# A change to a kernel

A Trainium2 kernel in Tile. Each change is traced through the code before it is run; then its result is given, and at the end why.

## The inputs

From the reference program:

~~~python
D_MODEL = 2048
BATCH = 1
SEQ = 256
DEPTH = 2
ALPHA = (2 * DEPTH) ** 0.25
BETA = (8 * DEPTH) ** -0.25
LN_EPS = 1e-5
RMS_EPS = 1e-6
ROPE_THETA = 10000.0
MLA_HEADS = 8
MLA_Q_RANK = 448
MLA_KV_RANK = 128
MLA_NOPE = 128
MLA_ROPE = 64
MLA_V = 128
Q_BLOCK = 128
RWKV_HEADS = 16
RWKV_HEAD = 64
RWKV_DIM = RWKV_HEADS * RWKV_HEAD
DECAY_LORA = 64
AAA_LORA = 64
GATE_LORA = 160
RWKV_GN_EPS = 64e-5
GDN_QK_HEADS = 4
GDN_V_HEADS = 8
GDN_DK = 128
GDN_DV = 128
GDN_CONV = 4
CHUNK = 64
RET_HEADS = 8
RET_DK = 64
RET_DV = 128
FFN_DIM = 5632
FFN_CONV = 3
MLA_COLS = MLA_Q_RANK + MLA_KV_RANK + MLA_ROPE
RWKV_COLS = 3 * RWKV_DIM + DECAY_LORA + AAA_LORA + GATE_LORA
EVEN_IN = MLA_COLS + RWKV_COLS
EVEN_OUT = MLA_HEADS * MLA_V + RWKV_DIM
GDN_COLS = 2 * GDN_QK_HEADS * GDN_DK + 2 * GDN_V_HEADS * GDN_DV + 2 * GDN_V_HEADS
RET_COLS = 2 * RET_HEADS * RET_DK + 2 * RET_HEADS * RET_DV
ODD_IN = GDN_COLS + RET_COLS
ODD_OUT = GDN_V_HEADS * GDN_DV + RET_HEADS * RET_DV
~~~

The reference program's inputs, by name, type and shape:

~~~text
x: float32 [1, 256, 2048]
positions: int32 [1, 256]
l0_w_in: float32 [2048, 4000]
l0_q_norm: float32 [448]
l0_w_uq: float32 [448, 1536]
l0_kv_norm: float32 [128]
l0_w_ukv: float32 [128, 2048]
l0_rwkv_mu: float32 [3360]
l0_rwkv_w0: float32 [1024]
l0_rwkv_w2: float32 [64, 1024]
l0_rwkv_a0: float32 [1024]
l0_rwkv_a2: float32 [64, 1024]
l0_rwkv_g2: float32 [160, 1024]
l0_rwkv_k_k: float32 [1024]
l0_rwkv_k_a: float32 [1024]
l0_rwkv_r_k: float32 [16, 64]
l0_rwkv_gn_w: float32 [1024]
l0_rwkv_gn_b: float32 [1024]
l0_w_out: float32 [2048, 2048]
l0_ln1_g: float32 [2048]
l0_ln1_b: float32 [2048]
l0_ffn_w_gate: float32 [2048, 5632]
l0_ffn_w_val: float32 [2048, 5632]
l0_ffn_conv_w: float32 [3, 5632]
l0_ffn_conv_b: float32 [5632]
l0_ffn_w_down: float32 [5632, 2048]
l0_ln2_g: float32 [2048]
l0_ln2_b: float32 [2048]
l1_w_in: float32 [2048, 6160]
l1_gdn_conv_w: float32 [4, 2048]
l1_gdn_A_log: float32 [8]
l1_gdn_dt_bias: float32 [8]
l1_gdn_norm: float32 [128]
l1_ret_gn_w: float32 [1024]
l1_ret_gn_b: float32 [1024]
l1_w_out: float32 [2048, 2048]
l1_ln1_g: float32 [2048]
l1_ln1_b: float32 [2048]
l1_ffn_w_gate: float32 [2048, 5632]
l1_ffn_w_val: float32 [2048, 5632]
l1_ffn_conv_w: float32 [3, 5632]
l1_ffn_conv_b: float32 [5632]
l1_ffn_w_down: float32 [5632, 2048]
l1_ln2_g: float32 [2048]
l1_ln2_b: float32 [2048]
~~~

## The kernel

This version passes the check below. Parts that the changes do not touch are left out, as marked.

~~~python
import math
from contextlib import ExitStack
import numpy as np
import concourse.bass as bass
import concourse.tile as tile
from concourse import mybir
F32 = mybir.dt.float32
F32R = mybir.dt.float32r
I32 = mybir.dt.int32
AF = mybir.ActivationFunctionType
ALU = mybir.AluOpType
AX = mybir.AxisListType
P = 128
T = 256
D = 2048
KT = D // P
# ... lines 17 to 76 left out
    for i, (w, kt, key) in enumerate(order):
# ... lines 78 to 83 left out
        for i, kt in uses:
# ... lines 85 to 126 left out
def _const_arrays():
# ... lines 128 to 151 left out
    inv = 10000.0 ** (-np.arange(0, 64, 2, dtype=np.float64) / 64.0)
    c["inv"] = inv[r % 32][:, None]
# ... lines 154 to 163 left out
def ret_decay():
    h = np.arange(8, dtype=np.float64)
# ... lines 166 to 175 left out
class Stream:
    HALF = CHUNK_BLOCKS // 2
    def __init__(self, k, name, dram):
        self.k, self.name, self.dram, self.order = k, name, dram, []
    def take(self, w, kt, key, n=1):
# ... lines 181 to 183 left out
        for q in range(n):
            self.order.append((w, kt, key if n == 1 else (key[0], key[1] + q)))
        if r == 0:
            self.raw = k.wpool.tile([P, CHUNK_BLOCKS * P], F32, name=f"wr_{self.name}_{c}", tag="wr", bufs=k.NWR)
            nc.sync.dma_start(self.raw, self.dram[c])
        g, r = divmod(r, self.HALF)
        assert r + n <= self.HALF
        if r == 0:
            raw = self.raw[:, g * self.HALF * P:(g + 1) * self.HALF * P]
            self.hi = k.wpool.tile([P, self.HALF * P], F32R, name=f"wh_{self.name}_{c}_{g}", tag="wh", bufs=k.NWS)
            self.lo = k.wpool.tile([P, self.HALF * P], F32R, name=f"wl_{self.name}_{c}_{g}", tag="wl", bufs=k.NWS)
# ... lines 195 to 198 left out
class K:
    def __init__(self, nc, tc, dram, out, taps=None):
        self.nc, self.tc, self.dram, self.out, self.taps = nc, tc, dram, out, taps or {}
# ... lines 202 to 204 left out
    def setup(self, ctx):
        nc, tc = self.nc, self.tc
        self.wpool = ctx.enter_context(tc.tile_pool(name="wpool", bufs=1))
        self.cpool = ctx.enter_context(tc.tile_pool(name="cpool", bufs=1))
        self.xpool = ctx.enter_context(tc.tile_pool(name="xpool", bufs=1))
        self.streams = {n: Stream(self, n, self.dram["w_" + n]) for n in PHASES}
        cb = self.cpool.tile([P, CCOLS], F32, name="cb")
        pb = self.cpool.tile([P, PCOLS], F32, name="pb")
        self.cb, self.pb = cb, pb
        xall = self.xpool.tile([P, KT, T], F32, name="xf")
# ... lines 215 to 226 stand in the diff
            self.nc.gpsimd.dma_start(self.taps[name][1], l.bitcast(F32))
    def c(self, name):
        o, n = COFF[name]
        return self.cb[:, o:o + n]
    def p(self, name, i=0, n=1):
        o = POFF[name] + i
        return self.pb[:, o:o + n]
# ... lines 234 to 236 left out
    def bank(self, tag, name):
        return self.psum.tile([P, 512], F32, name=name, tag=tag, bufs=self.banks[tag])
    def phase(self, ctx, name, **banks):
        self.banks = banks
        self.psum = ctx.enter_context(self.tc.tile_pool(name=f"psum_{name}", bufs=1, space=bass.MemoryType.PSUM,
# ... lines 242 to 250 left out
    BANKS0 = dict(mm=2, sm=2, c0=2, c1=2)
    BANKS1 = dict(mm=2, sm=2, c0=2, c1=2)
    def mac(self, out, hi, lo, xh, xl, first, last):
        mm = self.nc.tensor.matmul
        mm(out, hi, xh, start=first, stop=False)
        mm(out, lo, xh, start=False, stop=False)
        mm(out, hi, xl, start=False, stop=last)
# ... lines 258 to 263 stand in the diff
                self.mac(o, hi[r], lo[r], xh[kt][r], xl[kt][r], kt == kts[0], kt == kts[-1])
    def rsqrt(self, pool, s, n, name, ch=0):
        v = self.nc.vector
        h = pool.tile([P, n], F32, name=f"{name}_h", tag=f"rsh{n}_{ch}", bufs=2)
        v.tensor_scalar(h, s, -0.5, None, ALU.mult)
        return self.rsqrt_half(pool, h, n, name, ch)
    def rsqrt_half(self, pool, h, n, name, ch=0):
        v = self.nc.vector
        y = pool.tile([P, n], F32, name=f"{name}_y", tag=f"rsy{n}_{ch}", bufs=4)
        sh = pool.tile([P, n], I32, name=f"{name}_s", tag=f"rss{n}_{ch}", bufs=2)
        t = pool.tile([P, n], F32, name=f"{name}_t", tag=f"rst{n}_{ch}", bufs=2)
        v.tensor_scalar(sh, h.bitcast(I32), 1, None, ALU.logical_shift_right)
        v.tensor_scalar(y.bitcast(I32), sh, -1.0, float(0x5F3759DF + 0x40000000 - 0x00400000), ALU.mult, ALU.add)
        for _ in range(3):
            v.tensor_tensor(t, y, y, ALU.mult)
# ... lines 279 to 290 stand in the diff
        if i == 0:
            self.lnq = [q]
        elif i == 1:
            nc.gpsimd.tensor_tensor(self.accE, self.xf[0], e, ALU.add)
            nc.vector.tensor_tensor(self.accQ, self.lnq[0], q, ALU.add)
            self.lnq = []
        elif i < KT - self.LN_TAIL:
            nc.gpsimd.tensor_tensor(self.accE, self.accE, e, ALU.add)
            nc.vector.tensor_tensor(self.accQ, self.accQ, q, ALU.add)
        else:
            self.lnq.append(q)
# ... lines 302 to 309 stand in the diff
        st = []
        for j, parts in enumerate(([self.accE] + self.xf[KT - self.LN_TAIL:], [self.accQ] + self.lnq)):
            o = self.bank(bank, f"lnst{j}_{name}")
            st.append(o[:, :2])
            for n, a in enumerate(parts):
                for cc in range(2):
                    nc.tensor.matmul(o[:, cc:cc + 1], a[:, cc * P:cc * P + P], mean1, start=n == 0 and cc == 0,
                                     stop=n == len(parts) - 1, skip_group_check=True)
        mean = pool.tile([P, 2], F32, name=f"lnmean_{name}", tag="lnmean", bufs=1)
        var = pool.tile([P, 2], F32, name=f"lnvar_{name}", tag="lnvar", bufs=1)
        nm = pool.tile([P, 2], F32, name=f"lnnm_{name}", tag="lnnm", bufs=1)
        v.tensor_copy(mean, st[0])
        v.scalar_tensor_tensor(var, mean, -1.0, mean, ALU.mult, ALU.mult)
        v.scalar_tensor_tensor(var, var, LN_EPS, st[1], ALU.add, ALU.add)
# ... lines 324 to 347 stand in the diff
        st = self.streams[f"f{l}"]
        with ExitStack() as ctx:
            self.phase(ctx, f"f{l}", mm=4, sm=2)
            hp = ctx.enter_context(tc.tile_pool(name=f"hid{l}", bufs=1))
            tp = ctx.enter_context(tc.tile_pool(name=f"ftmp{l}", bufs=2))
            hh, hl = [], []
            ps = {}
            for grp in ffn_groups(l):
                outs = []
                for (w, c) in grp:
# ... lines 358 to 363 stand in the diff
                for (w, c) in grp:
                    if not w.endswith("val"):
                        continue
                    g, u = ps.pop((w.replace("val", "gate"), c)), ps.pop((w, c))
                    a = tp.tile([P, T], F32, name=f"fa{l}_{c}", tag="fa")
                    s = tp.tile([P, T], F32, name=f"fs{l}_{c}", tag="fs")
                    m = tp.tile([P, T], F32, name=f"fm{l}_{c}", tag="fm")
                    cw = f"l{l}_cw"
                    nc.scalar.activation(a, g, AF.Identity, bias=self.p(f"l{l}_cb", c), scale=self.p(cw, 2 * FT + c))
# ... lines 373 to 376 left out
                    h1 = hp.tile([P, T], F32R, name=f"hh{l}_{c}")
                    h2 = hp.tile([P, T], F32R, name=f"hl{l}_{c}")
                    self.split(m, h1, h2)
# ... lines 380 to 393 stand in the diff
            pi = rp.tile([P, T], self.dram["positions"].dtype, name="rp_i")
            nc.scalar.dma_start(pi, self.dram["positions"].partition_broadcast(P))
            ang = rp.tile([P, T], F32, name="rp_a")
            v.tensor_copy(ang, pi)
            v.tensor_scalar(ang, ang, self.c("inv"), None, ALU.mult)
            two_pi = 2.0 * math.pi
            h1 = 6.28125
            h2 = math.floor((two_pi - h1) * 2.0 ** 21) / 2.0 ** 21
            h3 = two_pi - h1 - h2
            magic = 12582912.0
            tabs = []
            for nm, ph in (("cos", 0.25), ("sin", 0.0)):
                n = rp.tile([P, T], F32, name=f"rp_n{nm}")
                m = rp.tile([P, T], F32, name=f"rp_m{nm}")
                t = pool.tile([P, T], F32, name=f"rope_{nm}")
                v.tensor_scalar(n, ang, 1.0 / two_pi, ph, ALU.mult, ALU.add)
                v.tensor_scalar(m, n, magic, None, ALU.add)
                v.tensor_scalar(n, m, -magic, None, ALU.add)
                v.scalar_tensor_tensor(m, n, -h1, ang, ALU.mult, ALU.add)
                v.scalar_tensor_tensor(m, n, -h2, m, ALU.mult, ALU.add)
                v.scalar_tensor_tensor(m, n, -h3, m, ALU.mult, ALU.add)
                if ph:
                    v.tensor_scalar(m, m, math.pi / 2.0, None, ALU.add)
                v.tensor_scalar(m, m, 3.1415925, -3.1415925, ALU.min, ALU.max)
                nc.scalar.activation(t, m, AF.Sin)
                tabs.append(t)
        self.cos, self.sin = tabs
    def rope(self, pool, src, name, out):
        nc = self.nc
        ps = self.bank("sm", f"rot_{name}")
        nc.tensor.matmul(ps[:, :T], self.c("rot"), src, start=True, stop=True)
        a = pool.tile([P, T], F32, name=f"ropea_{name}", tag="ropea", bufs=1)
        nc.gpsimd.tensor_tensor(a, src, self.cos, ALU.mult)
        nc.vector.tensor_tensor(out, ps[:, :T], self.sin, ALU.mult)
        nc.gpsimd.tensor_tensor(out, out, a, ALU.add)
    QW = 1056
    def tri_persist(self, pool, n):
        v = self.nc.vector
        self.tri_slots = []
        for i in range(n):
# ... lines 434 to 437 left out
            self.tri_slots.append((xt, x64))
        self.tri_n = 0
    def tri_inv(self, pool, nt, name, bank):
        nc, v, g = self.nc, self.nc.vector, self.nc.gpsimd
        mm = nc.tensor.matmul
# ... lines 443 to 446 left out
        for i, r in enumerate(blk):
# ... lines 448 to 461 left out
        eng = getattr(nc, self.ELIM)
        for s in range(1, 15):
            n = 15 - s
            tmp = pool.tile([16, 2, 8, 8], F32, name=f"te_{name}_{s}", tag="te", bufs=2)
            t4 = tmp.rearrange("p k a b -> p k (a b)")[:, :, :s * n].rearrange("p k (c t) -> p k c t", c=s)
            z = qk[:, :, 0:512].rearrange("p k (c t) -> p k c t", t=32)
            col = z[:, :, 0:s, s:s + 1].broadcast_to([16, 2, s, n])
            row = qk[:, :, 32 * s + s + 1:32 * s + 16].unsqueeze(2).broadcast_to([16, 2, s, n])
            dst = z[:, :, 0:s, s + 1:16]
            eng.tensor_tensor(t4, col, row, ALU.mult)
            eng.tensor_tensor(dst, dst, t4, ALU.add)
# ... lines 473 to 480 left out
        for i, r in enumerate(blk):
# ... lines 482 to 485 left out
        def step(nm, n, ops):
            ps = bank(f"tps_{name}_{nm}")
# ... lines 488 to 494 left out
        v.tensor_tensor(vv, o, self.c("lev16x").unsqueeze(1).broadcast_to([P, 4, 32]), ALU.mult)
# ... lines 496 to 526 left out
    ELIM = "gpsimd"
    def run_rolling(self, make, n, lag, before=None, side=(), after=None):
        live, started, side = [], 0, list(side)
        since, step = lag, 0
        while live or started < n or side:
            if started < n and len(live) < 2 and since >= lag:
                if before:
                    before(started)
                live.append((started, make(started)))
# ... lines 536 to 538 left out
            for item in list(live):
                with self.tc.high_priority(self.HP):
                    done = next(item[1], self) is self
# ... lines 542 to 546 left out
            if side and step > self.SIDE0 and (step % self.SIDE_EVERY == 0 or not live):
                try:
                    next(side[0])
                except StopIteration:
                    side.pop(0)
    def out_part(self, l, kts, last=False):
        st = self.streams[f"m{l}"]
        oh = {k: self.o[k][0] for k in kts}
        ol = {k: self.o[k][1] for k in kts}
        for g in out_groups():
            outs = [self.bank("mm", f"pso{l}_{kts[0]}_{c}")[:, :T] for c in g]
            self.proj(st, f"l{l}_w_out", g, kts, oh, ol, outs)
            for c, o in zip(g, outs):
                with self.tc.high_priority(self.HP if last else 0):
# ... lines 561 to 567 stand in the diff
        self.o[kt] = hl
        return hl
    def mixer0(self):
        tc = self.tc
        with ExitStack() as ctx:
            self.phase(ctx, "m0", **self.BANKS0)
            self.op = ctx.enter_context(tc.tile_pool(name="op0", bufs=1))
# ... lines 575 to 584 stand in the diff
        nc.gpsimd.memset(m[:, 0:1], 0.0)
        nc.scalar.activation(m[:, 1:], ps, AF.Copy, scale=self.p("mu", i))
        o = pool.tile([P, T], F32, name=f"sh_{name}", tag=tag or f"sh_{name}", bufs=3 if tag else 1)
        nc.vector.scalar_tensor_tensor(o, ps, self.mu1[:, i:i + 1], m[:, :T], ALU.mult, ALU.add)
        return o
    def mixer0_heads(self, st):
        nc, tc = self.nc, self.tc
        v, mm = nc.vector, nc.tensor.matmul
        ident = self.c("ident")
        with ExitStack() as ctx:
            kp = ctx.enter_context(tc.tile_pool(name="kp0", bufs=1))
            rp = ctx.enter_context(tc.tile_pool(name="rw0", bufs=2))
            mp = ctx.enter_context(tc.tile_pool(name="mla", bufs=1))
            self.mu1 = kp.tile([P, 27], F32, name="mu1")
            v.tensor_scalar(self.mu1, self.p("mu", 0, 27), -1.0, 1.0, ALU.mult, ALU.add)
            w0h = kp.tile([P, 16], F32, name="w0h")
            v.tensor_scalar(w0h, self.p("w0", 0, 16), 0.5, None, ALU.mult)
            kah = kp.tile([P, 8], F32, name="kah")
            v.tensor_scalar(kah, self.p("k_a", 0, 8), 0.5, None, ALU.mult)
            ka1 = kp.tile([P, 8], F32, name="ka1")
# ... lines 605 to 614 left out
            def w_in(key, out):
                self.proj(st, "l0_w_in", [key], range(KT), self.xh, self.xl, [out])
            def pair_proj(j, ps=None):
                r = []
                for n, kind in enumerate("rkv"):
                    o = ps if ps is not None and kind == "r" else self.bank("mm", f"ps{kind}{j}")[:, :T]
                    if o is not ps:
                        w_in((kind, j), o)
                    r.append(self.shift(kp, o, 8 * n + j, f"{kind}{j}", tag=f"sh_{kind}"))
                return r
            def mla_setup(d):
                stat = self.bank("sm", "mla_stat")
                one1 = self.c("ones")[:, :1]
                cqh, cql = [], []
                for i in range(4):
# ... lines 630 to 632 left out
                    t = mp.tile([P, T], F32, name=f"cq{i}", tag="cq", bufs=1)
                    sq = mp.tile([P, T], F32, name=f"cqs{i}", tag="cqs", bufs=1)
                    nc.scalar.activation(t[:n], o[:n], AF.Copy, scale=self.p("q_norm", i)[:n])
                    nc.scalar.activation(sq[:n], o[:n], AF.Square)
                    h = mp.tile([P, T], F32R, name=f"cqh{i}")
                    l = mp.tile([P, T], F32R, name=f"cql{i}")
                    self.split(t[:n], h[:n], l[:n])
                    cqh.append(h)
                    cql.append(l)
                    for cc in range(2):
                        mm(stat[:, cc:cc + 1], sq[:n, cc * P:cc * P + P], one1[:n], start=i == 0 and cc == 0, stop=i == 3,
                           skip_group_check=True)
                    if i == 3:
                        kraw = mp.tile([P, T], F32, name="kpe_raw", tag="ropeb", bufs=1)
                        nc.scalar.activation(kraw[64:], o[64:], AF.Copy)
                ms = mp.tile([P, 4], F32, name="mla_ms")
                v.tensor_scalar(ms[:, :2], stat[:, :2], 1.0 / 448.0, RMS_EPS, ALU.mult, ALU.add)
                kb = self.bank("sm", "kpe_ps")
                mm(kb[:, :T], self.c("sel")[64:], kraw[64:], start=True, stop=True)
                mm(kb[:, T:], self.c("rotsel")[64:], kraw[64:], start=True, stop=True)
                kpe = mp.tile([P, T], F32, name="kpe")
                kpt = mp.tile([P, T], F32, name="kpt", tag="cq", bufs=1)
                v.tensor_tensor(kpe, kb[:, :T], self.cos, ALU.mult)
                v.tensor_tensor(kpt, kb[:, T:], self.sin, ALU.mult)
# ... lines 657 to 660 left out
                ckv = mp.tile([P, T], F32, name="ckv", tag="cq", bufs=1)
                sqk = mp.tile([P, T], F32, name="ckvs", tag="cqs", bufs=1)
                statk = self.bank("sm", "mla_statk")
                nc.scalar.activation(ckv, o, AF.Copy, scale=self.p("kv_norm"))
# ... lines 665 to 668 left out
                rs = self.rsqrt(mp, ms, 4, "mla")
                qs = mp.tile([P, 2], F32, name="mla_qs")
                nqs = mp.tile([P, 2], F32, name="mla_nqs")
                v.tensor_scalar(qs, rs[:, :2], 192.0 ** -0.5, None, ALU.mult)
                v.tensor_scalar(nqs, qs, -1.0, None, ALU.mult)
                bc = self.bank("sm", "mla_bc")
                for cc in range(2):
                    mm(bc[:, cc * P:cc * P + P], rs[:, 2 + cc:3 + cc].broadcast_to([P, P]), ident, start=True, stop=True)
                v.tensor_tensor(ckv, ckv, bc[:, :T], ALU.mult)
                kvh = mp.tile([P, T], F32R, name="ckvh")
                kvl = mp.tile([P, T], F32R, name="ckvl")
                self.split(ckv, kvh, kvl)
                smask = mp.tile([P, 384], I32, name="cmask")
                nc.sync.dma_start(smask, self.dram["cmask"])
                sms = []
                for i in range(2):
                    sm = mp.tile([P, 384], F32, name=f"smk{i}")
                    nc.gpsimd.memset(sm, -1e30)
                    sms.append(sm)
                d.update(cqh=cqh, cql=cql, kvh=kvh, kvl=kvl, qs=qs, nqs=nqs, kpe=kpe, smask=smask, sms=sms)
                yield
            def mla_pair(i, d):
                cqh, cql, kvh, kvl = d["cqh"], d["cql"], d["kvh"], d["kvl"]
                qn, kn = [], []
                for h in (2 * i, 2 * i + 1):
                    o = self.bank("mm", f"psq{h}")[:, :T]
                    self.proj(st, "l0_w_uq", [("n", h)], range(4), cqh, cql, [o], rows={3: 64})
                    t = mp.tile([P, T], F32, name=f"qn{h}", tag=f"qn{h % 2}", bufs=1)
                    nc.scalar.activation(t, o, AF.Copy)
                    qn.append(t)
                o = self.bank("mm", f"psp{i}")[:, :T]
                self.proj(st, "l0_w_uq", [("p", i)], range(4), cqh, cql, [o], rows={3: 64})
                raw = mp.tile([P, T], F32, name=f"qpraw{i}", tag="ropeb", bufs=1)
                nc.scalar.activation(raw, o, AF.Copy)
                qp = mp.tile([P, T], F32, name=f"qp{i}", tag="qp", bufs=1)
                self.rope(mp, raw, f"qp{i}", qp)
                for h in (2 * i, 2 * i + 1):
                    o = self.bank("mm", f"psk{h}")[:, :T]
                    self.proj(st, "l0_w_ukv", [("k", h)], range(1), [kvh], [kvl], [o])
                    t = mp.tile([P, T], F32, name=f"kn{h}", tag=f"kn{h % 2}", bufs=1)
                    nc.scalar.activation(t, o, AF.Copy)
                    kn.append(t)
                hi, lo = st.take("l0_w_ukv", 0, ("v", 2 * i), 2)
                vt = []
                for cc in range(2):
# ... lines 714 to 716 left out
                    t = mp.tile([P, T], F32, name=f"vtm{i}{cc}", tag=f"vtm{cc}", bufs=1)
                    nc.scalar.activation(t, o, AF.Copy)
                    vt.append(t)
                yield
                for m in range(2):
# ... lines 722 to 729 left out
                    sm = d["sms"][m]
# ... lines 731 to 740 left out
                    for b, s in enumerate(cuts):
                        nc.scalar.activation(pr[:, s], sm[:, s], AF.Exp, bias=nb[:, b:b + 1],
                                             scale=d["qs"][:, b:b + 1], accum_out=su[:, b:b + 1])
# ... lines 744 to 747 left out
                    tp = self.bank("sm", f"pst{h}")
# ... lines 749 to 762 left out
            def pair_mix(j, rkv):
                r_, k_, v_ = rkv
                def bank(nm):
                    return self.bank(f"c{j % self.NCH}", nm)
                def tl(nm, shape=None, bufs=2):
                    return rp.tile(shape or [P, T], F32, name=f"{nm}{j}", tag=nm, bufs=bufs)
# ... lines 769 to 808 left out
                b0, kt, t3 = tl("rb0", bufs=1), tl("rkt", bufs=1), tl("rt3")
# ... lines 810 to 820 left out
                for src, dst, sc in ((b0, NB4, True), (kt, KA4, False)):
                    for h in range(2):
                        rr = slice(64 * h, 64 * h + 64)
                        pb = bank(f"rbig{j}{h}{int(sc)}")
# ... lines 825 to 828 left out
                        pb3 = pb.rearrange("p (c x) -> p c x", c=2)
                        if sc:
                            for cc in range(2):
                                nc.scalar.activation(d3[:, cc, :], pb3[:, cc, :], AF.Copy,
                                                     scale=ga[:, 2 * cc + h:2 * cc + h + 1])
# ... lines 834 to 838 left out
                for q, src in enumerate((v_[:, :P], v_[:, P:], kt[:, :P], b0[:, :P])):
                    nc.tensor.transpose(ptk[:, q * P:q * P + P], src, ident)
                tk = tl("rtk", [P, 4, P])
                nc.scalar.activation(tk[:, :3], ptk[:, :384].rearrange("p (a t) -> p a t", a=3), AF.Copy)
                for h in range(2):
                    nc.scalar.activation(tk[:, 3, 64 * h:64 * h + 64], ptk[:, 384 + 64 * h:448 + 64 * h], AF.Copy,
                                         scale=ga[:, h:h + 1])
                yield
                xt = None
                for xt in self.tri_inv(rp, NB[:, :, 0, :], f"r{j}", bank):
# ... lines 849 to 853 left out
                for cc in range(2):
# ... lines 855 to 867 left out
                    us.append(u)
                    yield
                    if cc == 0:
# ... lines 871 to 873 left out
                        for h in range(2):
                            nc.scalar.activation(ST[hh(h), hh(h)], pS[hh(h), hh(h)], AF.Copy, scale=cw[hh(h)])
# ... lines 876 to 886 left out
                self.group_norm(rp, py[:, :T].rearrange("p (g n) -> p g n", g=4), y3, 64, 64e-5, f"r{j}")
                pT = bank(f"ryt{j}")
                for cc in range(2):
                    nc.tensor.transpose(pT[:, cc * P:cc * P + P], y[:, cc * P:cc * P + P], ident)
                yt = y
                nc.scalar.activation(yt, pT[:, :T], AF.Identity, bias=self.p("gn_b", j), scale=self.p("gn_w", j))
# ... lines 893 to 896 left out
                nc.gpsimd.tensor_tensor(bv, bv, yt, ALU.add)
                v.tensor_tensor(bv, bv, g, ALU.mult)
                oh, ol = self.out_tile(0, 8 + j, j % 4)
                self.split(bv, oh, ol)
                self.tap_split(f"o0_{8 + j}", oh, ol)
                yield
            ps = [self.bank("mm" if i < 2 else "sm", f"psA{i}")[:, :T] for i in range(4)]
            self.proj(st, "l0_w_in", [("lora", 0), ("lora", 1), ("lora", 2), ("r", 0)], range(KT), self.xh, self.xl, ps)
            lora = [self.shift(kp, ps[i], 24 + i, f"lora{i}") for i in range(3)]
            nc.scalar.activation(lora[0][:64], lora[0][:64], AF.Tanh)
            for i in (1, 2):
                nc.scalar.activation(lora[i], lora[i], AF.Tanh, scale=0.5)
                v.tensor_scalar(lora[i], lora[i], 0.5, 0.5, ALU.mult, ALU.add)
            pj = [pair_proj(0, ps[3]), pair_proj(1)]
            def before(j):
                if j + 2 < 8:
                    pj.append(pair_proj(j + 2))
# ... lines 914 to 917 left out
            side = [mla_setup(d)] + [mla_pair(i, d) for i in range(4)]
            self.run_rolling(lambda j: pair_mix(j, pj[j]), 8, self.LAG0, before, side, after)
            self.out_part(0, [12, 13])
    def group_norm(self, pool, src, dst, n, eps, name):
# ... lines 922 to 926 left out
        v.tensor_reduce(mean, src, AX.X, ALU.add)
        v.tensor_scalar(mean, mean, -1.0 / n, None, ALU.mult)
        v.tensor_tensor(yc, src, mean.unsqueeze(2).broadcast_to([P, 4, n]), ALU.add)
        nc.scalar.activation(sq, yc, AF.Square)
        v.tensor_reduce(var, sq, AX.X, ALU.add)
        v.tensor_scalar(var, var, 1.0 / n, eps, ALU.mult, ALU.add)
        rs = self.rsqrt(pool, var, 4, f"gn_{name}")
        v.tensor_tensor(dst, yc, rs.unsqueeze(2).broadcast_to([P, 4, n]), ALU.mult)
    def rope_setup(self, pool):
        self.rope_tables(self.cpool, None) if not hasattr(self, "cos") else None
    def conv_silu(self, pool, ps, i, out, name):
        nc, v = self.nc, self.nc.vector
        c = pool.tile([P, T], F32, name=f"cv_{name}", tag="cv", bufs=1)
        th = pool.tile([P, T], F32, name=f"cvt_{name}", tag="cvt", bufs=2)
        nc.scalar.activation(c, ps, AF.Copy, scale=self.p("gcw", 48 + i))
        for d in (1, 2, 3):
            v.scalar_tensor_tensor(c[:, d:], ps[:, :T - d], self.p("gcw", 16 * (3 - d) + i), c[:, d:], ALU.mult, ALU.add)
        nc.scalar.activation(th, c, AF.Tanh, scale=0.5)
        c, th = (a.rearrange("p (c t) -> p c t", c=2) for a in (c, th))
        v.scalar_tensor_tensor(out, th, 1.0, c, ALU.add, ALU.mult)
    def silu2(self, pool, ps, out, name):
        th = pool.tile([P, T], F32, name=f"cvt_{name}", tag="cvt", bufs=2)
        self.nc.scalar.activation(th, ps, AF.Tanh, scale=0.5)
        self.nc.vector.scalar_tensor_tensor(out, th, 1.0, ps, ALU.add, ALU.mult)
    def mixer1(self):
        with ExitStack() as ctx:
            self.phase(ctx, "m1", **self.BANKS1)
            self.op = ctx.enter_context(self.tc.tile_pool(name="op1", bufs=1))
# ... lines 955 to 964 stand in the diff
        nc.scalar.dma_start(wab, self.dram["ab_w"])
        whl = kp.tile([P, KT, 32], F32R, name="wab_hl")
        w3 = wab.rearrange("p (k c) -> p k c", c=16)
        nc.scalar.activation(whl[:, :, :16], w3, AF.Copy)
        nc.gpsimd.tensor_tensor(whl[:, :, 16:], w3, whl[:, :, :16].bitcast(F32), ALU.subtract)
        pw = self.bank("sm", "ps_abw")
        for kt in range(KT):
            mm(pw[:16, :T], whl[:, kt, :16], self.xl[kt], start=kt == 0, stop=False, skip_group_check=True)
            mm(pw[:32, :T], whl[:, kt], self.xh[kt], start=kt == 0, stop=kt == KT - 1, skip_group_check=True)
        ab = kp.tile([32, T], F32, name="ab_hl")
        nc.scalar.activation(ab, pw[:32, :T], AF.Copy)
        ps = self.bank("sm", "ps_ab")
        for cc in range(2):
            nc.tensor.transpose(ps[:, 32 * cc:32 * cc + 32], ab[:, cc * P:cc * P + P], self.c("ident")[:32, :32])
# ... lines 979 to 986 left out
        nc.scalar.activation(beta, p3[:, :, :8], AF.Tanh, scale=0.5)
        v.tensor_scalar(beta, beta, 0.5, 0.5, ALU.mult, ALU.add)
        v.tensor_tensor(x, p3[:, :, 8:], self.p("dtb", 0, 8).unsqueeze(1).broadcast_to([P, 2, 8]), ALU.add)
        nc.scalar.activation(e, x, AF.Abs)
        nc.scalar.activation(e, e, AF.Exp, scale=-1.0)
# ... lines 992 to 1004 left out
        v.scalar_tensor_tensor(g, y, -1.0, al.unsqueeze(1).broadcast_to([P, 2, 8]), ALU.mult, ALU.mult)
        pc = self.bank("sm", "ps_gc")
# ... lines 1007 to 1012 left out
    def mixer1_heads(self, st):
        nc, tc = self.nc, self.tc
        v, mm = nc.vector, nc.tensor.matmul
        ident = self.c("ident")
        one1 = self.c("ones")[:, :1]
        with ExitStack() as ctx:
            kp = ctx.enter_context(tc.tile_pool(name="kp1", bufs=1))
            rp = ctx.enter_context(tc.tile_pool(name="ret", bufs=2))
            gctx = ctx.enter_context(ExitStack())
            gp = gctx.enter_context(tc.tile_pool(name="gdn", bufs=2))
            self.tri_persist(kp, 2)
            def g_proj(h):
                keys = [("q", h), ("k", h), ("v", 2 * h), ("v", 2 * h + 1)]
                if h == 0:
                    ps = [self.bank("mm" if n < 2 else "sm", f"ps{k}{i}")[:, :T] for n, (k, i) in enumerate(keys)]
                    self.proj(st, "l1_w_in", keys, range(KT), self.xh, self.xl, ps)
# ... lines 1029 to 1031 left out
                for n, (k, i) in enumerate(keys):
                    o = ps[n] if h == 0 else self.bank("mm", f"ps{k}{i}")[:, :T]
                    if h:
                        self.proj(st, "l1_w_in", [(k, i)], range(KT), self.xh, self.xl, [o])
                    self.conv_silu(gp, o, {"q": 0, "k": 4, "v": 8}[k] + i, dst[n], f"{k}{i}")
                Z = gp.tile([P, 2, T], F32, name=f"gZ{h}", tag="gZ", bufs=3)
                for m in range(2):
                    o = self.bank("mm", f"psz{h}{m}")[:, :T]
                    self.proj(st, "l1_w_in", [("z", 2 * h + m)], range(KT), self.xh, self.xl, [o])
                    self.silu2(gp, o, Z[:, m, :], f"z{h}{m}")
                return KQ, V, Z
            def g_mix(h, kqvz):
                KQ, V, Z = kqvz
                def bank(nm):
                    return self.bank(f"c{h % self.NCH}", nm)
# ... lines 1047 to 1099 left out
                for cc in range(2):
                    nc.scalar.activation(vt[:, cc], pv[:, T * cc:T * cc + T].rearrange("p (m t) -> p m t", m=2), AF.Copy,
                                         scale=rho[:, cc:cc + 1])
# ... lines 1103 to 1113 left out
                for cc in range(2):
                    if cc:
# ... lines 1116 to 1125 left out
                        for m in range(2):
# ... lines 1127 to 1129 left out
                            nc.scalar.activation(qs[:, m, :], pR[:, T + P * m:T + P * m + P], AF.Copy,
                                                 scale=egc[:, hh:hh + 1])
# ... lines 1132 to 1137 left out
                    us.append(u)
# ... lines 1139 to 1152 left out
                v.scalar_tensor_tensor(var.rearrange("p (c m) -> p c m", c=2), var.rearrange("p (c m) -> p c m", c=2),
                                       1.0 / 128.0, eps.unsqueeze(2).broadcast_to([P, 2, 2]), ALU.mult, ALU.add)
                rs = self.rsqrt(gp, var, 4, f"gn{h}")
                for q in range(4):
                    v.tensor_scalar(o[:, q, :], o[:, q, :], rs[:, q:q + 1], None, ALU.mult)
                pT = bank(f"goT{h}")
                for cc in range(2):
                    for m in range(2):
                        nc.tensor.transpose(pT[:, T * m + P * cc:T * m + P * cc + P], o[:, 2 * cc + m, :], ident)
# ... lines 1162 to 1172 left out
            pj.append(g_proj(1))
            def before(h):
                if h + 2 < 4:
                    pj.append(g_proj(h + 2))
            self.run_rolling(lambda h: g_mix(h, pj[h]), 4, self.LAG1, before)
            rv = [rp.tile([P, 1024], F32, name=f"rv{cc}", bufs=1) for cc in range(2)]
            for half in range(2):
                ps = [self.bank("mm", f"psrv{half}{cc}") for cc in range(2)]
                for kt in range(KT):
                    hi, lo = st.take("l1_w_in", kt, ("rv", 4 * half), 4)
                    for cc in range(2):
                        s = slice(cc * P, cc * P + P)
                        mm(ps[cc], self.xh[kt][:, s], hi, start=kt == 0, stop=False)
                        mm(ps[cc], self.xl[kt][:, s], hi, start=False, stop=False)
                        mm(ps[cc], self.xh[kt][:, s], lo, start=False, stop=kt == KT - 1)
                for cc in range(2):
                    nc.scalar.activation(rv[cc][:, 512 * half:512 * half + 512], ps[cc], AF.Copy)
            def r_proj(i):
                r = []
                for k in ("rq", "rk"):
                    o = self.bank("mm", f"ps{k}{i}")[:, :T]
                    self.proj(st, "l1_w_in", [(k, i)], range(KT), self.xh, self.xl, [o])
                    raw = rp.tile([P, T], F32, name=f"{k}raw{i}", tag="rraw")
                    nc.scalar.activation(raw, o, AF.Copy)
                    t = rp.tile([P, T], F32, name=f"{k}{i}", tag=k)
                    self.rope(rp, raw, f"{k}{i}", t)
                    r.append(t)
                z = rp.tile([P, 2, T], F32, name=f"rz{i}", tag="rz")
                for m in range(2):
                    o = self.bank("mm", f"psrg{i}{m}")[:, :T]
                    self.proj(st, "l1_w_in", [("rg", 2 * i + m)], range(KT), self.xh, self.xl, [o])
                    self.silu2(rp, o, z[:, m, :], f"rg{i}{m}")
                return r[0], r[1], z
            def r_mix(i, qkz):
                q, k, z = qkz
                dt = rm.tile([P, 2, 384], F32, name=f"rdt{i}", tag="rdt")
                nc.scalar.dma_start(dt, self.dram["rdecay"][2 * i:2 * i + 2].rearrange("h p t -> p h t"))
                po = self.bank("sm", f"ro{i}")
                for m in range(2):
                    h, rr = 2 * i + m, slice(64 * m, 64 * m + 64)
                    ps = self.bank("sm", f"rs{h}")
                    mm(ps[:, :T], k[rr, :P], q[rr, :], start=True, stop=True)
                    mm(ps[:, T:384], k[rr, P:], q[rr, P:], start=True, stop=True)
# ... lines 1216 to 1224 left out
                pT = self.bank("sm", f"roT{i}")
                for a in range(4):
                    nc.tensor.transpose(pT[:, a * P:a * P + P], yn[:, a, :], ident)
                for m in range(2):
                    h = 2 * i + m
                    f = rm.tile([P, T], F32, name=f"rf{h}", tag="rf")
                    nc.scalar.activation(f, pT[:, T * m:T * m + T], AF.Identity, bias=self.p("rgb", h),
                                         scale=self.p("rgw", h))
# ... lines 1233 to 1240 left out
            gctx.close()
            rm = ctx.enter_context(tc.tile_pool(name="retm", bufs=2))
# ... lines 1243 to 1245 left out
            pj.append(r_proj(2))
            hp(r_mix, 2, pj[2])
            pj.append(r_proj(3))
            hp(r_mix, 3, pj[3])
            self.out_part(1, list(range(8, 14)))
def build(nc, tc, dram, out, stages=("m0", "f0", "m1", "f1"), taps=None):
    with ExitStack() as ctx:
        k = K(nc, tc, dram, out, taps)
        k.setup(ctx)
        for s in stages:
            if s[0] == "f":
                k.ffn(int(s[1]))
            elif s == "m0":
                k.mixer0()
            elif s == "m1":
# ... lines 1261 to 1266 stand in the diff
def host_arrays(I):
    x = np.asarray(I["x"])
    a = {
        "x": np.ascontiguousarray(x.reshape(T, KT, P).transpose(2, 1, 0)),
        "positions": np.ascontiguousarray(np.asarray(I["positions"]).reshape(1, T)),
        "consts": const_block(),
        "params": pack_params(I),
        "cmask": causal_mask(),
        "rdecay": ret_decay(),
        "lora": pack_lora(I),
        "ab_w": np.ascontiguousarray(
            np.asarray(I["l1_w_in"])[:, 3072:3088].reshape(KT, P, 16).transpose(1, 0, 2)).reshape(P, KT * 16),
# ... lines 1279 to 1288 left out
def declare(nc, shapes):
    return {n: nc.dram_tensor(n, s, mybir.dt.from_np(np.dtype(t)), kind="ExternalInput").ap()
            for n, (s, t) in shapes.items()}
def program(nc, shapes, **kw):
    dram = declare(nc, shapes)
    out = nc.dram_tensor("y", (D, T), F32, kind="ExternalOutput").ap()
    with tile.TileContext(nc, schedule_with_timeline_sim=True) as tc:
        return build(nc, tc, dram, out, **kw)
def plan(inputs, new_bacc, **kw):
    arrays = host_arrays(inputs)
    shapes = {n: (a.shape, str(a.dtype)) for n, a in arrays.items()}
# ... lines 1300 to 1316 left out
~~~

## The check

Each version is built for the chip and then run in the instruction-level simulator with its race detector on. The run must end, and the outputs must be finite and agree with the reference within bounds. A version can fail by a data race, a semaphore race, a deadlock, NaN or inf, wrong values, a read of memory that it has not written, or a refusal by the build. The simulator fills memory that was never written with NaN and refuses most reads of bytes that still belong to an earlier tile. Tile gives a tile its slot at its first write; tiles of one tag take their slots in the order in which the code first writes them, while other ready work may be reordered; a deadlock over slots is found when the kernel is built.

## Change 1, to the kernel above

~~~diff
--- before.py
+++ after.py
@@ -215,12 +215,19 @@
         self.xf = [xall[:, i, :] for i in range(KT)]
         self.xh = [self.xpool.tile([P, T], F32R, name=f"xh{i}") for i in range(KT)]
         self.xl = [self.xpool.tile([P, T], F32R, name=f"xl{i}") for i in range(KT)]
-        for i in range(0, KT, 4):
-            nc.scalar.dma_start(xall[:, i:i + 4, :], self.dram["x"][:, i:i + 4, :])
-        for i in range(KT):
+        def load(i):
+            if i in self.XLOAD:
+                n = self.XLOAD[i]
+                nc.sync.dma_start(xall[:, i:i + n, :], self.dram["x"][:, i:i + n, :])
             self.split(self.xf[i], self.xh[i], self.xl[i])
-        nc.scalar.dma_start(cb, self.dram["consts"])
-        nc.scalar.dma_start(pb, self.dram["params"])
+            if i == KT - 1:
+                nc.sync.dma_start(pb, self.dram["params"])
+                nc.sync.dma_start(cb, self.dram["consts"])
+        self.make_x = [lambda i=i: load(i) for i in range(KT)]
+    XLOAD = {0: 1, 1: 1, 2: 2, 4: 4, 8: 4, 12: 4}
+    def need(self, kt, ahead=2):
+        while self.make_x and KT - len(self.make_x) <= kt + ahead:
+            self.make_x.pop(0)()
     def tap_split(self, name, h, l):
         if name in self.taps:
             self.nc.gpsimd.dma_start(self.taps[name][0], h.bitcast(F32))
@@ -258,6 +265,8 @@
     def proj(self, st, w, keys, kts, xh, xl, outs, rows=None):
         kts = list(kts)
         for kt in kts:
+            if xh is self.xh:
+                self.need(kt)
             for key, o in zip(keys, outs):
                 hi, lo = st.take(w, kt, key)
                 r = slice(0, (rows or {}).get(kt, P))
@@ -279,12 +288,16 @@
             v.tensor_tensor(t, t, h, ALU.mult)
             v.scalar_tensor_tensor(y, t, 1.5, y, ALU.add, ALU.mult)
         return y
-    def ln_start(self, pool, name):
+    def ln_start(self, name):
+        self.lnctx = ExitStack()
+        self.lnx = self.lnctx.enter_context(self.tc.tile_pool(name=f"lnx_{name}", bufs=1, side="right"))
+        self.lnsum = ExitStack()
+        pool = self.lnp = self.lnsum.enter_context(self.tc.tile_pool(name=f"ln_{name}", bufs=1, side="right"))
         self.accE = pool.tile([P, T], F32, name=f"accE_{name}", tag="accE", bufs=1)
         self.accQ = pool.tile([P, T], F32, name=f"accQ_{name}", tag="accQ", bufs=1)
     LN_TAIL = 1
-    def ln_tile(self, pool, name, i):
-        nc = self.nc
+    def ln_tile(self, name, i):
+        nc, pool = self.nc, self.lnp
         e = self.xf[i]
         q = pool.tile([P, T], F32, name=f"lnq_{name}_{i}", tag="lnq", bufs=2 + self.LN_TAIL)
         nc.scalar.activation(q, e, AF.Square)
@@ -302,8 +315,8 @@
     def ln_hp(self, *a, **kw):
         with self.tc.high_priority(self.HP):
             self.ln_finish(*a, **kw)
-    def ln_finish(self, pool, name, gname, bname, final=False):
-        nc = self.nc
+    def ln_finish(self, name, gname, bname, final=False):
+        nc, pool = self.nc, self.lnp
         v = nc.vector
         mean1 = self.c("mean1")[:, :1]
         bank = list(self.banks)[-1]
@@ -324,24 +337,36 @@
         v.tensor_scalar(var, var, LN_EPS, -0.5, ALU.max, ALU.mult)
         rs = self.rsqrt_half(pool, var, 2, f"ln_{name}")
         v.scalar_tensor_tensor(nm, mean, -1.0, rs, ALU.mult, ALU.mult)
-        bc = self.bank(bank, f"lnbc_{name}")
         ident = self.c("ident")
-        for j, src in enumerate((rs, nm)):
+        bc = []
+        for j, src in enumerate((nm, rs)):
+            o = self.bank(bank, f"lnbc{j}_{name}")[:, :T]
             for cc in range(2):
-                o = bc[:, j * T + cc * P:j * T + cc * P + P]
-                nc.tensor.matmul(o, src[:, cc:cc + 1].broadcast_to([P, P]), ident, start=True, stop=True)
-        for i in range(KT):
-            t = pool.tile([P, T], F32, name=f"lnt_{name}_{i}", tag="lnt", bufs=3)
+                nc.tensor.matmul(o[:, cc * P:cc * P + P], src[:, cc:cc + 1].broadcast_to([P, P]), ident,
+                                 start=True, stop=True)
+            t = self.lnx.tile([P, T], F32, name=f"lnb{j}_{name}")
+            (nc.vector.tensor_copy if j else nc.scalar.copy)(t, o)
+            bc.append(t)
+        nmb, rsb = bc
+        self.lnsum.close()
+        def apply(i):
+            t = self.lnx.tile([P, T], F32, name=f"lnt_{name}_{i}", tag="lnt", bufs=3)
             b, g = self.p(bname, i), self.p(gname, i)
-            v.tensor_tensor(t, self.xf[i], bc[:, :T], ALU.mult)
-            v.tensor_tensor(t, t, bc[:, T:], ALU.add)
-            if not final:
-                nc.scalar.activation(self.xh[i], t, AF.Identity, bias=b, scale=g)
-            nc.scalar.activation(self.xf[i], t, AF.Identity, bias=b, scale=g)
+            v.tensor_tensor(t, self.xf[i], rsb, ALU.mult)
+            eng = v if i < 2 or final and i % 2 else nc.gpsimd
+            eng.tensor_tensor(t, t, nmb, ALU.add)
             if final:
+                nc.scalar.activation(self.xf[i], t, AF.Identity, bias=b, scale=g)
                 nc.sync.dma_start(self.out[i * P:(i + 1) * P, :], self.xf[i])
             else:
+                nc.scalar.activation(self.xh[i], t, AF.Identity, bias=b, scale=g)
+                nc.gpsimd.tensor_scalar(self.xf[i], t, g, b, ALU.mult, ALU.add)
                 v.tensor_tensor(self.xl[i], self.xf[i], self.xh[i].bitcast(F32), ALU.subtract)
+            if i == KT - 1:
+                self.lnctx.close()
+        self.make_x = [lambda i=i: apply(i) for i in range(KT)]
+        if final:
+            self.need(KT)
     def ffn(self, l):
         nc, tc = self.nc, self.tc
         v = nc.vector
@@ -358,6 +383,7 @@
                     ps[w, c] = self.bank("mm", f"ps_{w}_{c}")[:, :T]
                     outs.append(ps[w, c])
                 for kt in range(KT):
+                    self.need(kt)
                     for (w, c), o in zip(grp, outs):
                         hi, lo = st.take(w, kt, c)
                         self.mac(o, hi, lo, self.xh[kt], self.xl[kt], kt == 0, kt == KT - 1)
@@ -380,14 +406,14 @@
                     hh.append(h1)
                     hl.append(h2)
             nm = f"f{l}"
-            self.ln_start(tp, nm)
+            self.ln_start(nm)
             for c in range(KT):
                 o = self.bank("mm", f"psd{l}_{c}")[:, :T]
                 self.proj(st, f"l{l}_ffn_w_down", [c], range(FT), hh, hl, [o])
                 with tc.high_priority(self.HP):
                     v.scalar_tensor_tensor(self.xf[c], self.xf[c], ALPHA, o, ALU.mult, ALU.add)
-                    self.ln_tile(tp, nm, c)
-            self.ln_hp(tp, nm, f"l{l}_ln2_g", f"l{l}_ln2_b", final=(l == 1))
+                    self.ln_tile(nm, c)
+            self.ln_hp(nm, f"l{l}_ln2_g", f"l{l}_ln2_b", final=(l == 1))
     def rope_tables(self, pool, ctx):
         nc, v = self.nc, self.nc.vector
         with self.tc.tile_pool(name="rp", bufs=1) as rp:
@@ -561,7 +587,7 @@
                     self.nc.vector.scalar_tensor_tensor(
                         self.xf[c], self.xf[c], 1.0 if self.residual else ALPHA, o, ALU.mult, ALU.add)
                     if last:
-                        self.ln_tile(self.lnp, f"m{l}", c)
+                        self.ln_tile(f"m{l}", c)
         self.residual = True
     def out_tile(self, l, kt, slot):
         hl = [self.op.tile([P, T], F32R, name=f"o{l}{n}{kt}", tag=f"o{n}{slot}", bufs=1) for n in "hl"]
@@ -575,10 +601,9 @@
             self.rope_setup(self.op)
             self.o, self.residual = {}, False
             self.mixer0_heads(self.streams["m0"])
-            self.lnp = ctx.enter_context(tc.tile_pool(name="lnp0", bufs=1))
-            self.ln_start(self.lnp, "m0")
+            self.ln_start("m0")
             self.out_part(0, [14, 15], last=True)
-            self.ln_hp(self.lnp, "m0", "l0_ln1_g", "l0_ln1_b")
+            self.ln_hp("m0", "l0_ln1_g", "l0_ln1_b")
     def shift(self, pool, ps, i, name, tag=None):
         nc = self.nc
         m = pool.tile([P, T + 1], F32, name=f"shm_{name}", tag="shm", bufs=2)
@@ -955,10 +980,9 @@
             self.rope_setup(self.op)
             self.o, self.residual = {}, False
             self.mixer1_heads(self.streams["m1"])
-            self.lnp = ctx.enter_context(self.tc.tile_pool(name="lnp1", bufs=1))
-            self.ln_start(self.lnp, "m1")
+            self.ln_start("m1")
             self.out_part(1, [14, 15], last=True)
-            self.ln_hp(self.lnp, "m1", "l1_ln1_g", "l1_ln1_b")
+            self.ln_hp("m1", "l1_ln1_g", "l1_ln1_b")
     def gdn_gates(self, kp):
         nc, v, mm = self.nc, self.nc.vector, self.nc.tensor.matmul
         wab = kp.tile([P, KT * 16], F32, name="wab")
@@ -1261,6 +1285,7 @@
                 k.mixer1()
         orders = {n: st.order for n, st in k.streams.items()}
         if "f1" not in stages:
+            k.need(KT)
             for i in range(KT):
                 nc.sync.dma_start(out[i * P:(i + 1) * P, :], k.xf[i])
     return orders
~~~

### Trace

1. The hunks in order.
 - setup: the x DMAs, the splits and the DMAs of `cb` and `pb` leave the body of `setup` for a closure `load(i)`, kept in `self.make_x`. Loads move to the sync queue. `XLOAD` and `need` are new.
 - proj: `need(kt)` when `xh is self.xh`.
 - ln_start, ln_tile, ln_finish: two right-side pools (`lnx_`, `ln_`); the `lnbc` bank becomes two banks copied to SBUF tiles `lnb0`, `lnb1`; the apply loop becomes deferred closures, with GpSimd adds and a GpSimd `tensor_scalar`.
 - ffn: `need(kt)` before the `take` loop; new LN signatures.
 - out_part, mixer0, mixer1: the `lnp0`, `lnp1` pools go; new signatures.
 - build: `need(KT)` before the debug output.

2. Arithmetic of `need`. The condition is `KT - len(self.make_x) <= kt + ahead`. With 16 closures and kt=0, counts 0, 1, 2 satisfy `<= 2`, so closures 0, 1, 2 run. At kt=7 the count goes to 10 (closures up to 9). At kt=13 the bound is 15, so closure 15 runs. kt=14 and 15 find an empty list. Each kt therefore finds `xh[kt]`, `xl[kt]` issued. `need(KT)` has bound 18 and drains everything.

3. Coverage of `XLOAD`: 0:1, 1:1, 2:2 (2,3), 4:4 (4–7), 8:4, 12:4 (12–15). All 16 tiles are covered once, and the DMA stands before the `split` that reads it. `xall` slices have shape [128, n, 256] on both sides. This part is sound.

4. Who writes `cb` and `pb` now? The only printed writers are `nc.sync.dma_start(pb, self.dram["params"])` and `nc.sync.dma_start(cb, self.dram["consts"])`, under `if i == KT - 1`. They are issued when closure 15 is popped, which step 2 puts at kt=13 of the first projection using `self.xh`. The old lines issued both inside `setup`, before any stage.

5. Who reads them first? The default stages start with "m0". `mixer0` calls `self.phase(...)`, opens `op0`, then `self.rope_setup(self.op)`, then `mixer0_heads`. `rope_setup` calls `rope_tables` because `cos` does not exist yet. There: `v.tensor_scalar(ang, ang, self.c("inv"), None, ALU.mult)`, with `c` returning `self.cb[:, o:o + n]`. This is a VectorE read of `cb` as a [P,1] scalar.

6. Could anything pop `make_x` before that? `need` is a new name, called only in `proj`, `ffn`, the final LN and `build`. The omitted lines are unchanged, so they cannot call it directly. The printed path to `rope_tables` has no `proj`: `phase`, the pool and `rope_setup` follow each other, and the top of `rope_tables` only opens `rp` and loads positions. All 16 closures are still pending at the read, so `cb` has no writer traced ahead of it.

7. Could the scheduler put the later DMA first? Dependences come from the order in which instructions are traced. A read followed by a write of the same tile is a write-after-read, so the DMA must come after the read, not before. Nothing supplies a read-after-write edge. Reordering of ready work cannot rescue it. Moreover the slot of `cb` comes only with its first write, which is that later DMA, so the read meets a tile with no written contents. This does not close.

8. A second instance in `mixer0_heads`: `v.tensor_scalar(self.mu1, self.p("mu", 0, 27), -1.0, 1.0, ...)`, then `w0h`, `kah`, all read `pb` before the `lora` projection that would pop closure 15. The same fault sits on another tile, and on all schedules.

9. If execution got past those, what would flow? `ang` from unwritten `inv` would be NaN, and `mu1` would spoil the shifts. That NaN would be a consequence of the read.

10. LN banks. For the mixers, `list(self.banks)[-1]` is `c1` with 2 buffers. `lnst0`, `lnst1` take both. They are read by `tensor_copy(mean, st[0])` and the `var` instruction before `lnbc0` and `lnbc1` are written. `nm` and `rs` both exist by then. For ffn the tag is `sm`, also 2. Each `lnbc` uses 256 fp32 columns, inside a 2 KiB bank. ScalarE copies j=0 and VectorE j=1 out of separate tiles. No conflict here.

11. Pool lifetimes. `lnsum.close()` follows the last read of `rs`, `nm` and the accumulators, in the matmuls. `lnx` lies below it on the right side and closes in closure 15, after the last read of `t`. `nmb` and `rsb` live in `lnx`, not in PSUM, so the phase change does not strand them. `lnb0` and `lnb1` differ by name, like `xh{i}`. `lnt` has 3 buffers, each read by ScalarE, and outside the final LN by GpSimd too, before reuse. The order is consistent.

12. New operands. GpSimd `tensor_tensor(t, t, nmb)` and `tensor_scalar(self.xf[i], t, g, b, ...)` touch only SBUF; the Trainium skill's PSUM page bars GpSimd from PSUM, and the bank is not an operand. The `xl` subtraction reads `xf` and `xh` after both are written.

13. An unprojected reader of `xl`: `gdn_gates` reads `self.xl[kt]` without `need`. Its call is in omitted lines. If it follows `g_proj(0)`, whose `proj` drains the list, it is safe; otherwise values would be stale. Not decidable here, and later than step 5.

14. Residuals: `self.xf[c]` in ffn's down projection is read after the up projections drained the list; in `out_part` after `mixer0_heads` did. No problem.

15. Weighing: the certain and earliest fault is the read of `cb` in `rope_tables` before its DMA is issued, with `pb` next. It holds on any schedule. A read of never-written memory is the expected form; NaN, or a build-time complaint about the unplaced tile, are less likely reports of the same fault. The forecast is failure by an unwritten read.

Verdict before the run: it reads memory that it has not written, or goes out of bounds (chance of passing: 4 in 100).

### Result

The version read memory that it had not written, or went out of bounds.

~~~text
RuntimeError: Attempt to read data for sbuf tensor cb_64 (id: 6) accessed memory that's uninitialized
~~~

## Trying a fix

Steps 4 to 8 found this: `cb_64` in the message is `cb`, read by `rope_tables` before closure 15 loads it; `pb` shares the fault. Both DMAs must be traced inside `setup`. `gdn_gates` also reads deferred tiles, hence a `need(kt)` for the possibility in step 13.

~~~diff
--- before.py
+++ after.py
@@ -221,7 +221,6 @@
                 nc.sync.dma_start(xall[:, i:i + n, :], self.dram["x"][:, i:i + n, :])
             self.split(self.xf[i], self.xh[i], self.xl[i])
-            if i == KT - 1:
-                nc.sync.dma_start(pb, self.dram["params"])
-                nc.sync.dma_start(cb, self.dram["consts"])
+        nc.scalar.dma_start(cb, self.dram["consts"])
+        nc.scalar.dma_start(pb, self.dram["params"])
         self.make_x = [lambda i=i: load(i) for i in range(KT)]
     XLOAD = {0: 1, 1: 1, 2: 2, 4: 4, 8: 4, 12: 4}
@@ -994,4 +993,5 @@
         pw = self.bank("sm", "ps_abw")
         for kt in range(KT):
+            self.need(kt)
             mm(pw[:16, :T], whl[:, kt, :16], self.xl[kt], start=kt == 0, stop=False, skip_group_check=True)
             mm(pw[:32, :T], whl[:, kt], self.xh[kt], start=kt == 0, stop=kt == KT - 1, skip_group_check=True)
~~~

Every printed reader of `cb` and `pb` now follows its DMA in the trace, while the x loads stay deferred on the sync queue. The added `need(kt)` does nothing once the list is empty and otherwise supplies the missing tiles. The patch takes no new space. The remaining risk is a fault that the first read hid: the right-side pools living across phases, their 5 KiB per partition, or the changed bank order. None is visible in the printed lines, so a pass is likely. Chance of passing: 84 in 100.

The patched version passed the check.

The run confirms that issuing both DMAs in `setup` clears the failure, and the outputs agree; the patched version was not run on a chip. This cures the fault. It gives up placing `cb` and `pb` behind the x loads; moving `rope_setup` and the `mu1` group after the `lora` projection is another possible place to mend, so the "must" of the try was too strict; it rests on left-out lines not reading `cb` or `pb` earlier. The `need(kt)` in `gdn_gates` was not tested alone and guards against a call order in left-out lines.

## Why change 1 failed

The rule is the check's: a version can fail by a read of memory that it has not written. Tile takes its dependences from trace order, so a DMA traced later is no source for an earlier read. Before the change the two DMAs stood in `setup`, ahead of every stage. A chip would be harmed too (not run): by the code nothing has loaded `inv` when the angles are computed, so the rope tables would be built from whatever the bytes held.

The trace in hindsight. Steps 4 to 6 decided it and hold. Recounted: `need(0)` issues closures 0 to 2, kt=13 gives bound 15 and issues the last, and `XLOAD` sums to 16. The result settles that `cb` was read unwritten, but does not name the reading instruction; `rope_tables` is the first printed one. Step 8's early read of `pb` follows from the code, but the failing run did not report it, and the patched version moves both loads at once. Step 13 rested on left-out lines, the call of `gdn_gates`; the failing run stopped before the second mixer, and the patched version adds `need(kt)` there, so neither run shows whether the call was sound without it. The pass agrees with steps 10 to 12 on the banks, the pools and the GpSimd operands, within the check.

To carry over. When a load is moved into a deferred closure, find the exact trip that issues it and list every reader of that tile traced earlier, including set-up code that runs before the first projection.
